# Named classes for the feed-forward descriptors and semaphore groups, with PSUM bank tables as lists

A Trainium2 kernel in raw Bass, reviewed for correctness before it was run.

## The reference

~~~python
import math
import jax, jax.numpy as jnp
from jax import lax
import numpy as np
D_MODEL = 1024
BATCH = 1
SEQ = 512
DEPTH = 1
N_META = 16
HEAD_DIM = 64
N_HEADS = 8
N_KV_HEADS = 2
Q_PER_KV = N_HEADS // N_KV_HEADS
ATTN_W = N_HEADS * HEAD_DIM
KV_W = N_KV_HEADS * HEAD_DIM
F_GROUPS = 8
F_GROUP_DIM = 64
F_W = F_GROUPS * F_GROUP_DIM
MIX_W = ATTN_W + F_W
IN_W = ATTN_W + 2 * KV_W + F_W
WINDOW = 128
BLOCK = 128
D_FF = 2816
ALIBI_MAX = 8.0
EPS = 1e-6
NEG = -1e30
kernel_name = "hybrid_swa_fnet_macaron_encoder"
def rms_norm(x, g):
    xf = x.astype(jnp.float32)
    y = xf * lax.rsqrt(jnp.mean(xf * xf, axis=-1, keepdims=True) + EPS)
    return (y * g.astype(jnp.float32)).astype(x.dtype)
def swiglu(x, w_gate, w_up, w_down):
    return (jax.nn.silu(x @ w_gate) * (x @ w_up)) @ w_down
def alibi_slopes():
    h = jnp.arange(1, N_HEADS + 1, dtype=jnp.float32)
    return jnp.exp2(-ALIBI_MAX * h / N_HEADS)
def windowed_gqa(q, k, v, sink):
    B = q.shape[0]
    slopes = alibi_slopes().reshape(N_KV_HEADS, Q_PER_KV)
    sink_f = sink.astype(jnp.float32).reshape(N_KV_HEADS, Q_PER_KV)
    scale = HEAD_DIM ** -0.5
    qm, qr = q[:, :N_META], q[:, N_META:]
    km, kr = k[:, :N_META], k[:, N_META:]
    vm, vr = v[:, :N_META], v[:, N_META:]
    S = qr.shape[1]
    nb = S // BLOCK
    qb = qr.reshape(B, nb, BLOCK, N_KV_HEADS, Q_PER_KV, HEAD_DIM)
    pad = ((0, 0), (BLOCK, BLOCK), (0, 0), (0, 0))
    kp = jnp.pad(kr, pad).reshape(B, nb + 2, BLOCK, N_KV_HEADS, HEAD_DIM)
    vp = jnp.pad(vr, pad).reshape(B, nb + 2, BLOCK, N_KV_HEADS, HEAD_DIM)
    kb = jnp.concatenate([kp[:, :-2], kp[:, 1:-1], kp[:, 2:]], axis=2)
    vb = jnp.concatenate([vp[:, :-2], vp[:, 1:-1], vp[:, 2:]], axis=2)
    tpos = N_META + jnp.arange(S).reshape(nb, BLOCK)
    kpos = N_META + (jnp.arange(nb)[:, None] - 1) * BLOCK + jnp.arange(3 * BLOCK)[None]
    dist = jnp.abs(tpos[:, :, None] - kpos[:, None, :])
    valid = (dist <= WINDOW) & (kpos[:, None, :] >= N_META) & (kpos[:, None, :] < N_META + S)
    bias_band = jnp.where(valid[:, None, None],
                          -slopes[None, :, :, None, None] * dist[:, None, None].astype(jnp.float32),
                          NEG)
    mpos = jnp.arange(N_META)
    dist_m = jnp.minimum(jnp.abs(tpos[:, :, None] - mpos[None, None, :]), WINDOW)
    bias_meta = -slopes[None, :, :, None, None] * dist_m[:, None, None].astype(jnp.float32)
    s_band = jnp.einsum('bnqkgd,bnskd->bnkgqs', qb, kb).astype(jnp.float32) * scale + bias_band[None]
    s_meta = jnp.einsum('bnqkgd,bmkd->bnkgqm', qb, km).astype(jnp.float32) * scale + bias_meta[None]
    s_sink = jnp.broadcast_to(sink_f[None, None, :, :, None, None], s_meta.shape[:-1] + (1,))
    p = jax.nn.softmax(jnp.concatenate([s_meta, s_band, s_sink], axis=-1), axis=-1)
    p_meta = p[..., :N_META].astype(v.dtype)
    p_band = p[..., N_META:N_META + 3 * BLOCK].astype(v.dtype)
    out_r = (jnp.einsum('bnkgqm,bmkd->bnqkgd', p_meta, vm)
             + jnp.einsum('bnkgqs,bnskd->bnqkgd', p_band, vb))
    out_r = out_r.reshape(B, S, ATTN_W)
    qmm = qm.reshape(B, N_META, N_KV_HEADS, Q_PER_KV, HEAD_DIM)
    kr0, vr0 = kr[:, :WINDOW], vr[:, :WINDOW]
    rpos = N_META + jnp.arange(WINDOW)
    d_mm = jnp.abs(mpos[:, None] - mpos[None, :]).astype(jnp.float32)
    d_mr = jnp.abs(mpos[:, None] - rpos[None, :])
    b_mm = -slopes[:, :, None, None] * d_mm[None, None]
    b_mr = jnp.where((d_mr <= WINDOW)[None, None],
                     -slopes[:, :, None, None] * d_mr[None, None].astype(jnp.float32), NEG)
    s_mm = jnp.einsum('bqkgd,bmkd->bkgqm', qmm, km).astype(jnp.float32) * scale + b_mm[None]
    s_mr = jnp.einsum('bqkgd,bskd->bkgqs', qmm, kr0).astype(jnp.float32) * scale + b_mr[None]
    s_ms = jnp.broadcast_to(sink_f[None, :, :, None, None], s_mm.shape[:-1] + (1,))
    pm = jax.nn.softmax(jnp.concatenate([s_mm, s_mr, s_ms], axis=-1), axis=-1)
    out_m = (jnp.einsum('bkgqm,bmkd->bqkgd', pm[..., :N_META].astype(v.dtype), vm)
             + jnp.einsum('bkgqs,bskd->bqkgd', pm[..., N_META:N_META + WINDOW].astype(v.dtype), vr0))
    out_m = out_m.reshape(B, N_META, ATTN_W)
    return jnp.concatenate([out_m, out_r], axis=1)
def fourier_mix(f):
    B, L, _ = f.shape
    ff = f.astype(jnp.float32).reshape(B, L, F_GROUPS, F_GROUP_DIM)
    y = jnp.fft.fft2(ff, axes=(1, 3), norm="ortho").real
    return y.reshape(B, L, F_W).astype(f.dtype)
def setup_inputs(seed: int = 0) -> dict:
    key = jax.random.key(seed)
    ks = jax.random.split(key, 24)
    f32 = jnp.float32
    def nrm(k, shape, scale):
        return jax.random.normal(k, shape, f32) * scale
    def gain(k, n):
        return 1.0 + 0.05 * jax.random.normal(k, (n,), f32)
    return {
        "x": jax.random.normal(ks[0], (BATCH, SEQ, D_MODEL), f32),
        "meta_tokens": nrm(ks[1], (N_META, D_MODEL), 1.0),
        "ffn1_norm": gain(ks[2], D_MODEL),
        "ffn1_w_gate": nrm(ks[3], (D_MODEL, D_FF), D_MODEL ** -0.5),
        "ffn1_w_up": nrm(ks[4], (D_MODEL, D_FF), D_MODEL ** -0.5),
        "ffn1_w_down": nrm(ks[5], (D_FF, D_MODEL), D_FF ** -0.5),
        "mix_norm": gain(ks[6], D_MODEL),
        "w_in": nrm(ks[7], (D_MODEL, IN_W), D_MODEL ** -0.5),
        "q_norm": gain(ks[8], HEAD_DIM),
        "k_norm": gain(ks[9], HEAD_DIM),
        "sink": nrm(ks[10], (N_HEADS,), 0.5),
        "attn_out_norm": gain(ks[11], ATTN_W),
        "fourier_out_norm": gain(ks[12], F_W),
        "w_out": nrm(ks[13], (MIX_W, D_MODEL), MIX_W ** -0.5),
        "ffn2_norm": gain(ks[14], D_MODEL),
        "ffn2_w_gate": nrm(ks[15], (D_MODEL, D_FF), D_MODEL ** -0.5),
        "ffn2_w_up": nrm(ks[16], (D_MODEL, D_FF), D_MODEL ** -0.5),
        "ffn2_w_down": nrm(ks[17], (D_FF, D_MODEL), D_FF ** -0.5),
        "final_norm": gain(ks[18], D_MODEL),
    }
def reference(x, meta_tokens, ffn1_norm, ffn1_w_gate, ffn1_w_up, ffn1_w_down,
              mix_norm, w_in, q_norm, k_norm, sink, attn_out_norm, fourier_out_norm,
              w_out, ffn2_norm, ffn2_w_gate, ffn2_w_up, ffn2_w_down, final_norm):
    B = x.shape[0]
    meta = jnp.broadcast_to(meta_tokens[None].astype(x.dtype), (B, N_META, D_MODEL))
    h = jnp.concatenate([meta, x], axis=1)
    L = h.shape[1]
    for _ in range(DEPTH):
        h = h + 0.5 * swiglu(rms_norm(h, ffn1_norm), ffn1_w_gate, ffn1_w_up, ffn1_w_down)
        u = rms_norm(h, mix_norm) @ w_in
        q = u[..., :ATTN_W].reshape(B, L, N_HEADS, HEAD_DIM)
        k = u[..., ATTN_W:ATTN_W + KV_W].reshape(B, L, N_KV_HEADS, HEAD_DIM)
        v = u[..., ATTN_W + KV_W:ATTN_W + 2 * KV_W].reshape(B, L, N_KV_HEADS, HEAD_DIM)
        f = u[..., ATTN_W + 2 * KV_W:]
        q = rms_norm(q, q_norm)
        k = rms_norm(k, k_norm)
        a_out = windowed_gqa(q, k, v, sink)
        f_out = fourier_mix(f)
        mixed = jnp.concatenate([rms_norm(a_out, attn_out_norm),
                                 rms_norm(f_out, fourier_out_norm)], axis=-1)
        h = h + mixed @ w_out
        h = h + 0.5 * swiglu(rms_norm(h, ffn2_norm), ffn2_w_gate, ffn2_w_up, ffn2_w_down)
        h = rms_norm(h, final_norm)
    return h[:, N_META:]
_drawn_inputs = setup_inputs
def setup_inputs(seed=0):
    import zlib
    import numpy as np
    out = dict(_drawn_inputs(seed))
    spreads = {}
    factors = {'q_norm': 2.879, 'ffn2_norm': 3.946, 'sink': 5.015}
    for name, (base, spread) in spreads.items():
        noise = np.random.default_rng([zlib.crc32(name.encode()), seed]).standard_normal(out[name].shape)
        drawn = base * np.exp(spread * noise) if base else spread * noise
        out[name] = __import__('jax').numpy.asarray(drawn.astype(out[name].dtype))
    for name, factor in factors.items():
        out[name] = (out[name] * factor).astype(out[name].dtype)
    return out
~~~

## The kernel before

This version passed the check below.

Parts that the change does not touch are left out, as marked.

~~~python
from contextlib import ExitStack
from types import SimpleNamespace
import numpy as np
import concourse.bass as bass
from concourse import mybir
F32 = mybir.dt.float32
F32R = mybir.dt.float32r
ALU = mybir.AluOpType
ACT = mybir.ActivationFunctionType
AX_X = mybir.AxisListType.X
P = 128
D_MODEL, SEQ, N_META = 1024, 512, 16
L = SEQ + N_META
HEAD_DIM, N_HEADS, N_KV = 64, 8, 2
GROUP = N_HEADS // N_KV
ATTN_W = N_HEADS * HEAD_DIM
KV_W = N_KV * HEAD_DIM
F_W = 512
F_DIM = 64
IN_W = ATTN_W + 2 * KV_W + F_W
WINDOW = 128
D_FF = 2816
EPS = 1e-6
MASKED = -float(2 ** 100)
KD = D_MODEL // P
KF = D_FF // P
NB = SEQ // P
HALF = L // 2
RING = 4
SLOT = 8
DOWN_UNITS = [(0, 6), (6, 6), (12, 5), (17, 5)]
U_FFN1_A = 0
U_FFN1_B = U_FFN1_A + 2 * KF
U_IN = U_FFN1_B + 4 * KD
U_OUT = U_IN + IN_W // P
U_FFN2_A = U_OUT + KD
U_FFN2_B = U_FFN2_A + 2 * KF
IN_ORDER = ["f0", "f1", "f2", "f3", "v", "k", "q0", "q1", "q2", "q3"]
IN_BANKS = [4, 0, 2]
META_W = N_META + 2
KEYS_W = META_W + SEQ + META_W
SCORE_W = [META_W + 2 * P, META_W + 3 * P, META_W + 3 * P, META_W + 2 * P]
SCORE_AT = [0, 0, META_W + P, META_W + 2 * P]
BIAS_AT = [sum(SCORE_W[:b]) for b in range(NB)]
BIAS_W = sum(SCORE_W)
MAX_W = max(SCORE_W)
# ... lines 47 to 53 left out
STEPS = [(b, g) for b in range(NB) for g in range(N_KV)]
SEG_BASE = [sum(len(segments(b)) for b, _ in STEPS[:s]) for s in range(len(STEPS) + 1)]
def split_constant(a):
    a = np.asarray(a, np.float64).astype(np.float32)
    bits = a.view(np.uint32)
    hi = ((bits + np.uint32(0x7FF) + ((bits >> np.uint32(12)) & np.uint32(1))) & np.uint32(0xFFFFF000)).view(np.float32)
    return hi, a - hi
def constant_tables():
    ident = np.eye(P, dtype=np.float32)
# ... lines 63 to 68 left out
    channel = np.stack(split_constant(channel / np.sqrt(F_DIM)))
    pos, t = np.arange(L), np.arange(1, HALF + 1)
    phase = 2 * np.pi * (np.outer(pos, t) % L) / L
    wave = np.stack([np.cos(phase), np.sin(phase)], axis=1) / np.sqrt(L)
    wave[:, 1, HALF - 1] = 0.0
    rows = np.zeros((1 + NB, P, 2, HALF))
    rows[0, :N_META] = wave[:N_META]
    rows[1:] = wave[N_META:].reshape(NB, P, 2, HALF)
    position = np.stack(split_constant(rows.transpose(1, 0, 2, 3).reshape(P, -1)))
    bias = np.full((P, BIAS_W), MASKED, np.float32)
    q = np.arange(P)
    for b in range(NB):
        for col, _, n in segments(b):
            at = BIAS_AT[b] + col
            if n == 0:
                dist = np.abs(N_META + b * P + q[:, None] - np.arange(N_META)[None])
                bias[:, at:at + N_META] = -np.minimum(dist, WINDOW)
            else:
                dist = np.abs(b * P + q[:, None] - ((n - 1) * P + q[None]))
                bias[:, at:at + P] = np.where(dist <= WINDOW, -dist, MASKED)
    return {"square": square, "channel": channel.astype(np.float32),
            "position": position.astype(np.float32), "bias": bias}
def build(nc, t, out):
    with ExitStack() as ctx:
        top = [((nc.sbuf_base + 31) // 32) * 32]
        def width(shape):
            n = 4
            for s in shape[1:]:
                n *= s
            return (n + 31) // 32 * 32
        def persist(name, shape, dt=F32):
            at = top[0]
            top[0] += width(shape)
            return nc.alloc_sbuf_tensor_at(name, shape, dt, offset=at)
        def region(start, items):
            got, at = {}, start
            for name, shape, dt in items:
                got[name] = nc.alloc_sbuf_tensor_at(name, shape, dt, offset=at)
                at += width(shape)
            return got, at
        xT = persist("xT", [P, KD, L])
        rstd = persist("rstd", [P, L])
        square = persist("square", [P, 3, P])
        gains = persist("gains", [P, 3, KD])
# ... lines 113 to 121 left out
        row_rstd = persist("row_rstd", [P, NB])
        scratch_a = [persist(f"scratch_a{p}", [P, L]) for p in range(2)]
        scratch_b = [persist(f"scratch_b{p}", [P, L]) for p in range(2)]
        raw = [persist(f"raw{s}", [P, SLOT, P]) for s in range(RING)]
# ... lines 126 to 150 left out
        tb, tb_end = region(mix_end - 4 * width([P, 4, SEQ]), [("position_hi", [P, 1 + NB, 2, HALF], F32R),
                                                               ("position_lo", [P, 1 + NB, 2, HALF], F32R)])
        position_hi, position_lo = tb["position_hi"], tb["position_lo"]
        assert tb_end <= mix_end
        fr, fr_end = region(x_region, [("f_out", [P, 4, SEQ], F32), ("z_hi0", [P, 1 + NB, 2 * P], F32R), ("z_lo0", [P, 1 + NB, 2 * P], F32R),
                                       ("z_hi1", [P, 1 + NB, 2 * P], F32R), ("z_lo1", [P, 1 + NB, 2 * P], F32R)])
        assert fr_end <= h_region
        f_out, z_hi, z_lo = fr["f_out"], [fr["z_hi0"], fr["z_hi1"]], [fr["z_lo0"], fr["z_lo1"]]
        ar, ar_end = region(x_region + width([P, 4, SEQ]), [
            ("probs0", [P, GROUP, MAX_W], F32), ("probs1", [P, GROUP, MAX_W], F32),
            ("attn0", [P, GROUP, P], F32), ("attn1", [P, GROUP, P], F32), ("inv_den", [P, GROUP, P], F32), ("attn_sq", [P, GROUP, P], F32)])
# ... lines 162 to 166 left out
            ("pt_hi1", [P, GROUP, P], F32R), ("pt_lo1", [P, GROUP, P], F32R), ("attn_gained", [P, GROUP, P], F32)])
        assert br_end <= h_region + 2 * width([P, 4, L])
        slopes, attn_gained = br["slopes"], br["attn_gained"]
        pt_hi, pt_lo = [br["pt_hi0"], br["pt_hi1"]], [br["pt_lo0"], br["pt_lo1"]]
        er, er_end = region(x_region, [("y_rows", [P, NB, D_MODEL], F32), ("final_gain", [P, D_MODEL], F32)])
        assert er_end <= h_region
        y_rows, final_gain = er["y_rows"], er["final_gain"]
        ps = ctx.enter_context(nc.psum_tensor("ps", [P, 8, 512], F32))
        ident, ones, pair_ones = square[:, 0, :], square[:, 1, :], square[:, 2, :]
        def sem(name):
            return ctx.enter_context(nc.semaphore(name))
        x_landed = [sem(f"x_landed{i}") for i in range(NB + 1)]
        square_landed, small_landed = sem("square_landed"), sem("small_landed")
        mix_tables_landed, position_landed, gain_row_landed = sem("mix_tables_landed"), sem("position_landed"), sem("gain_row_landed")
        raw_landed = [sem(f"raw_landed{s}") for s in range(RING)]
        hi_ready, split_ready, unit_used = sem("hi_ready"), sem("split_ready"), sem("unit_used")
        constants_ready = sem("constants_ready")
        x_turned, x_copied = sem("x_turned"), sem("x_copied")
        norms = [SimpleNamespace(hi=sem(f"xg_hi_ready_{n}"), ready=sem(f"xg_ready_{n}"), sq=sem(f"squares_ready_{n}"),
                                 sq_used=sem(f"squares_used_{n}"), root=sem(f"root_ready_{n}"), rstd=sem(f"rstd_ready_{n}"))
                 for n in ("ffn1", "mix", "ffn2")]
        ffns = [SimpleNamespace(**{k: sem(f"{k}_{n}") for k in (
            "gate_scaled", "up_scaled", "silu_ready", "act_ready", "h_hi_ready", "h_ready",
            "x_updated", "turned", "turned_read")}) for n in ("ffn1", "ffn2")]
        in_read = sem("in_read")
        f_hi_ready, f_ready = sem("f_hi_ready"), sem("f_ready")
        fills_ready = sem("fills_ready")
        v_turned, v_hi_ready, v_ready = sem("v_turned"), sem("v_hi_ready"), sem("v_ready")
        qk_sq_ready, qk_summed, qk_root_ready = sem("qk_sq_ready"), sem("qk_summed"), sem("qk_root_ready")
        qk_inv_ready, qk_normed, qk_hi_ready, qk_ready = sem("qk_inv_ready"), sem("qk_normed"), sem("qk_hi_ready"), sem("qk_ready")
        z_done, z_hi_ready, z_ready = sem("z_done"), sem("z_hi_ready"), sem("z_ready")
        waves_done, sine_copied, waves_read = sem("waves_done"), sem("sine_copied"), sem("waves_read")
        fsq_ready, fsq_summed, f_root_ready, rstd_f_ready = sem("fsq_ready"), sem("fsq_summed"), sem("f_root_ready"), sem("rstd_f_ready")
        f_normed, mix_f_hi_ready, mix_f_ready = sem("f_normed"), sem("mix_f_hi_ready"), sem("mix_f_ready")
        slopes_ready = sem("slopes_ready")
        scores_done, max_ready, shift_ready, exp_done = sem("scores_done"), sem("max_ready"), sem("shift_ready"), sem("exp_done")
        pt_done, pt_hi_ready, pt_ready, pv_used = sem("pt_done"), sem("pt_hi_ready"), sem("pt_ready"), sem("pv_used")
        den_inverted, attn_ready = sem("den_inverted"), sem("attn_ready")
        attn_sq_ready, attn_sq_summed, gained_ready = sem("attn_sq_ready"), sem("attn_sq_summed"), sem("gained_ready")
        mix_a_hi_ready, mix_a_ready = sem("mix_a_hi_ready"), sem("mix_a_ready")
        a_root_ready, rstd_a_ready = sem("a_root_ready"), sem("rstd_a_ready")
        attn_part_scaled, x_plus_f, x_mixed = sem("attn_part_scaled"), sem("x_plus_f"), sem("x_mixed")
        sums_ready, mean_ready, final_root, final_rstd, rows_scaled, stored = (
            sem("sums_ready"), sem("mean_ready"), sem("final_root"), sem("final_rstd"), sem("rows_scaled"), sem("stored"))
        def count(i, k0, k1=0):
            return k0 if i is None else i * k1 + k0
        def need(eng, semaphore, value):
            if not isinstance(value, int) or value > 0:
                eng.wait_ge(semaphore, value)
        FFN = [SimpleNamespace(n=0, tokens=L, first=0, spans=[(0, HALF), (HALF, HALF)], unit_a=U_FFN1_A, unit_b=U_FFN1_B,
                               gate_bank=lambda p: 4 * p, up_bank=lambda p: 4 * p + 2, down_bank=lambda p: 2 * p, s=ffns[0]),
               SimpleNamespace(n=1, tokens=SEQ, first=N_META, spans=[(0, SEQ)], unit_a=U_FFN2_A, unit_b=U_FFN2_B,
                               gate_bank=lambda p: 4 - 2 * p, up_bank=lambda p: 5 - 2 * p, down_bank=lambda p: p, s=ffns[1])]
        def banks(bank, spans):
            n = spans[0][1]
            return ps[:, bank, 0:n] if len(spans) == 1 else ps[:, bank:bank + 2, 0:n]
        def like(ap, spans):
            return ap if len(spans) == 1 else ap.rearrange("p (a n) -> p a n", a=2)
        HALVES = FFN[0].spans
        def pairs(eng, steps, body):
            body(0, 0, 0, None)
            body(1, 1, 0, None)
            with eng.Fori(0, (steps - 2) // 2) as i:
                body(0, 2, 2, i)
                body(1, 3, 2, i)
        block = ctx.enter_context(nc.Block())
        @block.sync
        def _(sp):
            def raw_slot(n, i=None, per=0):
                need(sp, split_ready, count(i, n + 1 - RING, per))
                return raw[n % RING], raw_landed[n % RING]
# ... lines 238 to 240 left out
            def ffn(f, w_gate, w_up, w_down):
                def step_a(parity, k0, k1, i):
                    column = count(i, k0 * P, k1 * P)
                    load_columns(w_gate, f.unit_a + 2 * k0, column, i, 2 * k1)
                    load_columns(w_up, f.unit_a + 2 * k0 + 1, column, i, 2 * k1)
                def step_b(parity, k0, k1, i):
                    for j, (f0, n) in enumerate(DOWN_UNITS):
                        slot, landed = raw_slot(f.unit_b + 4 * k0 + j, i, 4 * k1)
                        src = w_down.rearrange("(k p) n -> p k n", p=P)[:, f0:f0 + n, bass.ds(count(i, k0 * P, k1 * P), P)]
                        sp.dma_start(slot[:, 0:n, :], src).then_inc(landed, 16)
# ... lines 251 to 286 left out
        def _(pool):
# ... lines 288 to 295 left out
            for g in range(N_KV):
# ... lines 297 to 299 left out
                nc.gpsimd.memset(v_hi[0:32, g, 0, dims].bitcast(F32), 0.0).then_inc(fills_ready, 1)
            pool.wait_ge(unit_used, U_FFN2_B)
            pool.dma_start(final_gain[:], t["final_norm"].rearrange("(a n) -> a n", a=1).to_broadcast([P, D_MODEL])).then_inc(gain_row_landed, 16)
        FILLS = 2 + 2 * N_KV
        @block.scalar
        def _(act):
            def split_hi(n, tiles, i=None, per=0):
                act.wait_ge(raw_landed[n % RING], count(i, landed_count(n), 16 * per // RING))
                need(act, unit_used, count(i, n + 1 - RING, per))
                nc.scalar.activation(w_hi[n % RING][:, 0:tiles, :], raw[n % RING][:, 0:tiles, :], ACT.Copy).then_inc(hi_ready, 1)
            def gained_hi(norm, ready, k, k1, i, first, spans, squares=None):
                s = norms[norm]
                chunk = count(i, k, k1)
                n = sum(w for _, w in spans)
                if squares is None:
                    need(act, s.sq_used, count(i, k, k1))
                act.wait_ge(ready, count(i, k + 1, k1))
                nc.scalar.activation(xg_hi[:, chunk, 0:n], xT[:, chunk, first:first + n], ACT.Copy,
                                     scale=gains[:, norm, bass.ds(chunk, 1)]).then_inc(s.hi, 1)
                if squares is None:
                    nc.scalar.activation(scratch_a[k % 2][:, 0:n], xT[:, chunk, first:first + n], ACT.Square).then_inc(s.sq, 1)
            def norm_root(norm, bank, spans):
                n = sum(w for _, w in spans)
                act.wait_ge(norms[norm].sq_used, KD)
                nc.scalar.activation(like(rstd[:, 0:n], spans), banks(bank, spans), ACT.Sqrt, bias=eps[:, 0:1],
                                     scale=1.0 / D_MODEL).then_inc(norms[norm].root, 1)
            def ffn(f, at_first, at_second):
                s = f.s
                def finish_a(parity, k0, k1, i):
                    act.wait_ge(s.gate_scaled, count(i, k0 + 1, k1))
                    a = scratch_a[parity][:, 0:f.tokens]
                    nc.scalar.activation(a, a, ACT.Silu).then_inc(s.silu_ready, 1)
                    act.wait_ge(s.act_ready, count(i, k0 + 1, k1))
                    nc.scalar.activation(h_hi[:, count(i, k0, k1), 0:f.tokens], scratch_b[parity][:, 0:f.tokens],
                                         ACT.Copy).then_inc(s.h_hi_ready, 1)
                def step_a(parity, k0, k1, i):
                    split_hi(f.unit_a + 2 * k0, KD, i, 2 * k1)
                    split_hi(f.unit_a + 2 * k0 + 1, KD, i, 2 * k1)
# ... lines 338 to 343 left out
                def finish_b(k0, k1, i):
                    if f.n == 0:
                        gained_hi(1, s.x_updated, k0, k1, i, 0, HALVES)
                    else:
                        act.wait_ge(s.turned, count(i, k0 + 1, k1))
                        for b in range(NB):
                            last = nc.scalar.activation(scratch_a[k0 % 2][:, b * P:(b + 1) * P], ps[:, 6 + k0 % 2, b * P:(b + 1) * P],
                                                        ACT.Square, accum_out=row_sums[:, b, bass.ds(count(i, k0, k1), 1)])
                        last.then_inc(sums_ready, 1)
                def step_b(parity, k0, k1, i):
                    for j, (_, n) in enumerate(DOWN_UNITS):
                        if j == 3:
# ... lines 356 to 378 left out
            def start():
                for k in range(KD):
                    gained_hi(0, x_copied, k, 0, None, 0, HALVES, squares=start_sq)
                for k in range(KD):
                    nc.scalar.activation(start_sq[:, k, :], xT[:, k, :], ACT.Square).then_inc(norms[0].sq, 1)
            ffn(FFN[0], start, lambda: norm_root(0, 6, HALVES))
            def in_finish(e):
# ... lines 386 to 419 left out
            K_AT = IN_ORDER.index("k")
# ... lines 421 to 436 left out
            QK = len(IN_ORDER) - K_AT
# ... lines 438 to 447 left out
            def copy_sine(c):
                act.wait_ge(waves_done, c + 1)
                if c >= 2:
                    act.wait_ge(waves_read, c - 1)
                nc.scalar.activation(scratch_b[c % 2][:, 0:HALF], ps[:, 7, 0:HALF], ACT.Copy).then_inc(sine_copied, 1)
            def square_f(c):
                act.wait_ge(waves_read, c + 1)
                need(act, fsq_summed, c - 1)
                nc.scalar.activation(scratch_a[c % 2][:, 0:SEQ], f_out[:, c, :], ACT.Square).then_inc(fsq_ready, 1)
            z_split(0)
            qk_root(QK - 1)
# ... lines 459 to 517 left out
            for d in range(KD):
# ... lines 519 to 523 left out
                else:
                    gained_hi(2, x_mixed, d - 1, 0, None, N_META, FFN[1].spans)
            def second_norm():
                gained_hi(2, x_mixed, KD - 1, 0, None, N_META, FFN[1].spans)
            ffn(FFN[1], second_norm, lambda: norm_root(2, 6, FFN[1].spans))
            act.wait_ge(ffns[1].turned, KD)
            for b in range(NB):
                last = nc.scalar.activation(scratch_a[1][:, b * P:(b + 1) * P], ps[:, 7, b * P:(b + 1) * P], ACT.Square,
                                            accum_out=row_sums[:, b, KD - 1:KD])
            last.then_inc(sums_ready, 1)
# ... lines 534 to 536 left out
        def _(dve):
            def split_lo(n, tiles, i=None, per=0):
                dve.wait_ge(hi_ready, count(i, n + 1, per))
                s = n % RING
                nc.vector.tensor_tensor(w_lo[s][:, 0:tiles, :], raw[s][:, 0:tiles, :], w_hi[s][:, 0:tiles, :].bitcast(F32),
                                        ALU.subtract).then_inc(split_ready, 1)
            def gained_lo(norm, k, k1, i, first, n):
                chunk = count(i, k, k1)
                dve.wait_ge(norms[norm].hi, count(i, k + 1, k1))
                nc.vector.scalar_tensor_tensor(xg_lo[:, chunk, 0:n], xT[:, chunk, first:first + n], gains[:, norm, bass.ds(chunk, 1)],
                                               xg_hi[:, chunk, 0:n].bitcast(F32), ALU.mult, ALU.subtract).then_inc(norms[norm].ready, 1)
            def norm_inverse(norm, n):
                dve.wait_ge(norms[norm].root, 1)
                nc.vector.reciprocal(rstd[:, 0:n], rstd[:, 0:n]).then_inc(norms[norm].rstd, 1)
                dve.wait_ge(norms[norm].rstd, 1)
            def ffn(f, at_first, norm):
                s = f.s
                r = like(rstd[:, 0:f.tokens], f.spans)
                def scale_gate(parity, k0, k1, i):
                    dve.wait_ge(unit_used, count(i, f.unit_a + 2 * k0 + 1, 2 * k1))
                    nc.vector.tensor_tensor(like(scratch_a[parity][:, 0:f.tokens], f.spans), banks(f.gate_bank(parity), f.spans), r,
                                            ALU.mult).then_inc(s.gate_scaled, 1)
                def finish_a(parity, k0, k1, i):
                    a, b = scratch_a[parity][:, 0:f.tokens], scratch_b[parity][:, 0:f.tokens]
                    dve.wait_ge(unit_used, count(i, f.unit_a + 2 * k0 + 2, 2 * k1))
                    nc.vector.tensor_tensor(like(b, f.spans), banks(f.up_bank(parity), f.spans), r, ALU.mult).then_inc(s.up_scaled, 1)
                    dve.wait_ge(s.up_scaled, count(i, k0 + 1, k1))
                    dve.wait_ge(s.silu_ready, count(i, k0 + 1, k1))
                    nc.vector.tensor_tensor(b, b, a, ALU.mult).then_inc(s.act_ready, 1)
                    dve.wait_ge(s.h_hi_ready, count(i, k0 + 1, k1))
                    chunk = count(i, k0, k1)
                    nc.vector.tensor_tensor(h_lo[:, chunk, 0:f.tokens], b, h_hi[:, chunk, 0:f.tokens].bitcast(F32),
                                            ALU.subtract).then_inc(s.h_ready, 1)
                def step_a(parity, k0, k1, i):
                    split_lo(f.unit_a + 2 * k0, KD, i, 2 * k1)
                    if k0 > 1:
                        scale_gate(1 - parity, k0 - 1, k1, i)
                    split_lo(f.unit_a + 2 * k0 + 1, KD, i, 2 * k1)
                    if k0 == 0:
                        at_first()
                    else:
                        if k0 == 1:
                            norm_inverse(norm, f.tokens)
                            scale_gate(0, 0, 0, None)
                        finish_a(1 - parity, k0 - 1, k1, i)
                def finish_b(parity, k0, k1, i):
                    chunk = count(i, k0, k1)
                    x = xT[:, chunk, f.first:L]
                    dve.wait_ge(unit_used, count(i, f.unit_b + 4 * k0 + 4, 4 * k1))
                    total = x if f.n == 0 else scratch_b[parity][:, 0:SEQ]
                    nc.vector.scalar_tensor_tensor(like(total, f.spans), banks(f.down_bank(parity), f.spans), 0.5, like(x, f.spans),
                                                   ALU.mult, ALU.add).then_inc(s.x_updated, 1)
                    if f.n == 0:
                        gained_lo(1, k0, k1, i, 0, L)
                def gain_rows(k0, k1, i):
                    dve.wait_ge(sums_ready, count(i, k0 + 1, k1))
                    cols = bass.ds(count(i, k0 * P, k1 * P), P)
                    for b in range(NB):
                        last = nc.vector.tensor_tensor(y_rows[:, b, cols], ps[:, 6 + k0 % 2, b * P:(b + 1) * P], final_gain[:, cols], ALU.mult)
                    last.then_inc(s.turned_read, 1)
                def step_b(parity, k0, k1, i):
                    for j, (_, n) in enumerate(DOWN_UNITS):
                        if j == 3:
                            if k0 == 0:
                                scale_gate(1, KF - 1, 0, None)
                                finish_a(1, KF - 1, 0, None)
                            else:
                                finish_b(1 - parity, k0 - 1, k1, i)
                        split_lo(f.unit_b + 4 * k0 + j, n, i, 4 * k1)
                    if f.n == 1 and k0 >= 1:
                        gain_rows(k0 - 1, k1, i)
# ... lines 608 to 613 left out
            dve.wait_ge(small_landed, 16 * SMALL)
            nc.vector.tensor_scalar(neg_sinks[:], sinks[:], -1.0, None, ALU.mult).then_inc(constants_ready, 1)
            def start():
                dve.wait_ge(x_turned, 1)
# ... lines 618 to 627 left out
            K_AT = IN_ORDER.index("k")
            QK = len(IN_ORDER) - K_AT
            def in_finish(e):
                b = scratch_b[e % 2]
                dve.wait_ge(unit_used, U_IN + e + 1)
                if e >= 2:
                    done, value = {"f": (f_ready, e - 1), "v": (v_turned, 1), "k": (qk_normed, 1),
                                   "q": (qk_ready, 4 + 2 * (e - 2 - K_AT))}[IN_ORDER[e - 2][0]]
                    dve.wait_ge(done, value)
                nc.vector.tensor_tensor(like(b[:], HALVES), banks(IN_BANKS[e % 3], HALVES), like(rstd[:], HALVES), ALU.mult).then_inc(in_read, 1)
            def f_low(e):
                c = int(IN_ORDER[e][1])
# ... lines 640 to 704 left out
            def waves(c):
# ... lines 706 to 708 left out
                nc.vector.tensor_tensor(f_out[:, c, 0:near], cosine[:, N_META - 1:HALF - 1], sine[:, N_META - 1:HALF - 1], ALU.subtract)
                nc.vector.tensor_tensor(f_out[:, c, near:SEQ][:, ::-1], cosine, sine, ALU.add).then_inc(waves_read, 1)
            z_low(0)
            z_low(1)
# ... lines 713 to 727 left out
            def maxima(s, half):
# ... lines 729 to 734 left out
                nc.vector.scalar_tensor_tensor(neg_max[:, n, :], score_max[:, n, :], -(HEAD_DIM ** -0.5), neg_sinks[:, heads],
                                               ALU.mult, ALU.min).then_inc(shift_ready, 1)
                dve.wait_ge(shift_ready, 2 * n + 1)
                nc.vector.tensor_tensor(sink_diff[:, n, :], neg_max[:, n, :], sinks[:, heads], ALU.add).then_inc(shift_ready, 1)
# ... lines 739 to 744 left out
            def normalize(s):
# ... lines 746 to 750 left out
                nc.vector.tensor_tensor(attn[b % 2][rows].rearrange("p a n -> p (a n)"), ps[rows, 6, :],
                                        inv_den[rows].rearrange("p a n -> p (a n)"), ALU.mult).then_inc(attn_ready, 1)
            def gain_attn(b):
                dve.wait_ge(attn_ready, 2 * (b + 1))
                need(dve, mix_a_hi_ready, b)
                gain = out_gain[:, 0, :].unsqueeze(2).to_broadcast([P, GROUP, P])
                nc.vector.tensor_tensor(attn_gained[:], attn[b % 2][:], gain, ALU.mult).then_inc(gained_ready, 1)
                dve.wait_ge(mix_a_hi_ready, b + 1)
                nc.vector.tensor_tensor(mix_a_lo[:, :, b * P:(b + 1) * P], attn_gained[:], mix_a_hi[:, :, b * P:(b + 1) * P].bitcast(F32),
# ... lines 760 to 763 left out
            for c in range(4):
                nc.vector.scalar_tensor_tensor(f_out[:, c, :], f_out[:, c, :], out_gain[:, 1, c:c + 1], rstd_f[:], ALU.mult,
                                               ALU.mult).then_inc(f_normed, 1)
            for c in range(4):
                dve.wait_ge(mix_f_hi_ready, c + 1)
# ... lines 769 to 783 left out
            def out_finish(e):
                p, x = e % 2, xT[:, e, N_META:L]
                dve.wait_ge(unit_used, U_OUT + e + 1)
                nc.vector.tensor_tensor(scratch_b[p][:, 0:SEQ], ps[:, 2 * p + 1, :], rstd_a[:], ALU.mult).then_inc(attn_part_scaled, 1)
                nc.vector.tensor_tensor(x, ps[:, 2 * p, :], x, ALU.add).then_inc(x_plus_f, 1)
                dve.wait_ge(attn_part_scaled, e + 1)
                dve.wait_ge(x_plus_f, e + 1)
                nc.vector.tensor_tensor(x, x, scratch_b[p][:, 0:SEQ], ALU.add).then_inc(x_mixed, 1)
                gained_lo(2, e, 0, None, N_META, SEQ)
            split_lo(U_OUT, KD)
# ... lines 794 to 811 left out
            dve.wait_ge(final_rstd, 1)
            dve.wait_ge(ffns[1].turned_read, KD)
            for b in range(NB):
                nc.vector.tensor_scalar(y_rows[:, b, :], y_rows[:, b, :], row_rstd[:, b:b + 1], None, ALU.mult).then_inc(rows_scaled, 1)
        @block.tensor
        def _(pe):
            def mm3(outs, hi, lo, x_hi, x_lo, start, stop):
                for n, (w, x) in enumerate(((hi, x_hi), (hi, x_lo), (lo, x_hi))):
                    for o, m in zip(outs, x):
                        last = nc.tensor.matmul(o, w, m, start=start and n == 0, stop=stop and n == 2)
                return last
            def out_spans(bank, spans):
                return [ps[:, bank + a, 0:n] for a, (_, n) in enumerate(spans)]
            def xg(k, spans):
                return [xg_hi[:, k, c:c + n] for c, n in spans], [xg_lo[:, k, c:c + n] for c, n in spans]
            def sum_squares(norm, k, bank, spans, i=None, k1=0):
                pe.wait_ge(norms[norm].sq, count(i, k + 1, k1))
                sq = start_sq[:, k, :] if norm == 0 else scratch_a[k % 2]
                for o, (c, n) in zip(out_spans(bank, spans), spans):
                    last = nc.tensor.matmul(o, ones, sq[:, c:c + n], start=first_sum(k, i), stop=last_sum(k, i),
                                            skip_group_check=True)
                last.then_inc(norms[norm].sq_used, 1)
            def first_sum(k, i):
                return k == 0 and i is None
            def last_sum(k, i):
                return k == KD - 1
            def ffn(f, norm, stat_bank, free):
                s = f.s
                def step_a(parity, k0, k1, i):
                    unit = f.unit_a + 2 * k0
                    gate, up = out_spans(f.gate_bank(parity), f.spans), out_spans(f.up_bank(parity), f.spans)
                    if k0 < 2:
                        free(k0)
                    else:
                        pe.wait_ge(s.up_scaled, count(i, k0 - 1, k1))
                    pe.wait_ge(split_ready, count(i, unit + 1, 2 * k1))
                    g, u = unit % RING, (unit + 1) % RING
                    if k0 == 0:
                        pe.wait_ge(split_ready, unit + 2)
                        for k in range(KD):
                            pe.wait_ge(norms[norm].ready, k + 1)
                            a = mm3(gate, w_hi[g][:, k], w_lo[g][:, k], *xg(k, f.spans), k == 0, k == KD - 1)
                            if k == KD - 1:
                                a.then_inc(unit_used, 1)
                            b = mm3(up, w_hi[u][:, k], w_lo[u][:, k], *xg(k, f.spans), k == 0, k == KD - 1)
                        b.then_inc(unit_used, 1)
                        for k in ([KD - 1] if f.n else range(KD)):
                            sum_squares(norm, k, stat_bank, f.spans)
                        return
                    for k in range(KD):
                        a = mm3(gate, w_hi[g][:, k], w_lo[g][:, k], *xg(k, f.spans), k == 0, k == KD - 1)
                    a.then_inc(unit_used, 1)
                    pe.wait_ge(split_ready, count(i, unit + 2, 2 * k1))
                    for k in range(KD):
                        b = mm3(up, w_hi[u][:, k], w_lo[u][:, k], *xg(k, f.spans), k == 0, k == KD - 1)
                    b.then_inc(unit_used, 1)
                def turn_rows(k, i=None, k1=0):
                    pe.wait_ge(s.x_updated, count(i, k + 1, k1))
                    need(pe, s.turned_read, count(i, k, k1))
                    for b in range(NB):
                        last = nc.tensor.transpose(ps[:, 6 + k % 2, b * P:(b + 1) * P],
                                                   scratch_b[k % 2][:, b * P:(b + 1) * P], ident)
                    last.then_inc(s.turned, 1)
                def step_b(parity, k0, k1, i):
                    y = out_spans(f.down_bank(parity), f.spans)
                    if k0 == 0 and f.n == 0:
                        pe.wait_ge(s.up_scaled, KF - 1)
                    need(pe, s.x_updated, count(i, k0 - 1, k1))
                    for j, (f0, n) in enumerate(DOWN_UNITS):
                        unit = f.unit_b + 4 * k0 + j
                        slot = unit % RING
                        pe.wait_ge(split_ready, count(i, unit + 1, 4 * k1))
                        if k0 == 0:
                            pe.wait_ge(s.h_ready, f0 + n)
                        for m in range(n):
                            h = f0 + m
                            a = mm3(y, w_hi[slot][:, m], w_lo[slot][:, m], [h_hi[:, h, c:c + w] for c, w in f.spans],
                                    [h_lo[:, h, c:c + w] for c, w in f.spans], h == 0, h == KF - 1)
                        a.then_inc(unit_used, 1)
                        if j == 1 and k0 >= 1:
                            if f.n == 0:
                                sum_squares(1, k0 - 1, 6, f.spans, i, k1)
                            else:
# ... lines 895 to 903 left out
            for k in range(KD):
# ... lines 905 to 909 left out
                last.then_inc(x_turned, 1)
            ffn(FFN[0], 0, 6, lambda c: pe.wait_ge(norms[0].root, 1) if c else None)
            K_AT = IN_ORDER.index("k")
            def qk_sums(n):
# ... lines 914 to 922 left out
            for j, name in enumerate(IN_ORDER):
# ... lines 924 to 928 left out
                elif j:
                    pe.wait_ge(ffns[0].x_updated, KD - 2 + j)
                for k in range(KD):
                    if j == 0:
                        pe.wait_ge(norms[1].ready, k + 1)
                    last = mm3(outs, w_hi[slot][:, k], w_lo[slot][:, k], *xg(k, HALVES), k == 0, k == KD - 1)
                last.then_inc(unit_used, 1)
                if j == 0:
                    sum_squares(1, KD - 1, 6, HALVES)
                if name == "k":
                    v = scratch_b[IN_ORDER.index("v") % 2]
                    pe.wait_ge(in_read, IN_ORDER.index("v") + 1)
                    pe.wait_ge(norms[1].root, 1)
                    nc.tensor.transpose(ps[0:N_META, 7, 0:P], v[:, 0:N_META], ident)
                    for b in range(NB):
# ... lines 944 to 987 left out
            for c in range(4):
                pe.wait_ge(fsq_ready, c + 1)
                nc.tensor.matmul(ps[:, 0, :], ones, scratch_a[c % 2][:, 0:SEQ], start=c == 0, stop=c == 3).then_inc(fsq_summed, 1)
            def scores(s, half):
                b, g = STEPS[s]
# ... lines 993 to 1077 left out
SMALL = 3 + 1 + 3 * N_KV + 1
EXPS = 3
_INS = ["x", "meta_tokens", "ffn1_norm", "ffn1_w_gate", "ffn1_w_up", "ffn1_w_down", "mix_norm", "w_in", "q_norm", "k_norm",
        "sink", "attn_out_norm", "fourier_out_norm", "w_out", "ffn2_norm", "ffn2_w_gate", "ffn2_w_up", "ffn2_w_down", "final_norm"]
def kernel(**inputs):
# ... lines 1083 to 1086 left out
    for name, a in [(n, inputs[n]) for n in _INS] + list(constant_tables().items()):
        a = np.ascontiguousarray(a)
        arrays[f"in_{name}_dram"] = a
        tensors[name] = nc.dram_tensor(f"in_{name}_dram", a.shape, mybir.dt.from_np(a.dtype), kind="ExternalInput").ap()
    out = nc.dram_tensor("out_0_dram", (1, SEQ, D_MODEL), F32, kind="ExternalOutput").ap()
# ... lines 1092 to 1095 left out
~~~

## The change

The change replaces anonymous `SimpleNamespace` records with three small classes: `NormSems`, `FfnSems` and `Ffn`. The PSUM bank choice of each feed-forward pass becomes a two-entry list indexed by step parity, in place of a lambda. The token count is derived from the spans and is no longer passed separately. The emitted program is meant to stay the same.

~~~diff
--- before.py
+++ after.py
@@ -1,6 +1,5 @@
 from contextlib import ExitStack
-from types import SimpleNamespace
 import numpy as np
 import concourse.bass as bass
 from concourse import mybir
 F32 = mybir.dt.float32
@@ -87,8 +86,33 @@
                 dist = np.abs(b * P + q[:, None] - ((n - 1) * P + q[None]))
                 bias[:, at:at + P] = np.where(dist <= WINDOW, -dist, MASKED)
     return {"square": square, "channel": channel.astype(np.float32),
             "position": position.astype(np.float32), "bias": bias}
+class NormSems:
+    def __init__(self, sem, name):
+        self.hi = sem(f"xg_hi_ready_{name}")
+        self.ready = sem(f"xg_ready_{name}")
+        self.sq = sem(f"squares_ready_{name}")
+        self.sq_used = sem(f"squares_used_{name}")
+        self.root = sem(f"root_ready_{name}")
+        self.rstd = sem(f"rstd_ready_{name}")
+class FfnSems:
+    def __init__(self, sem, name):
+        self.gate_scaled = sem(f"gate_scaled_{name}")
+        self.silu_ready = sem(f"silu_ready_{name}")
+        self.up_scaled = sem(f"up_scaled_{name}")
+        self.act_ready = sem(f"act_ready_{name}")
+        self.h_hi_ready = sem(f"h_hi_ready_{name}")
+        self.h_ready = sem(f"h_ready_{name}")
+        self.x_updated = sem(f"x_updated_{name}")
+        self.turned = sem(f"turned_{name}")
+        self.turned_read = sem(f"turned_read_{name}")
+class Ffn:
+    def __init__(self, n, first, spans, unit_a, unit_b, gate_bank, up_bank, down_bank, sems):
+        self.n, self.first, self.spans, self.tokens = n, first, spans, sum(w for _, w in spans)
+        self.unit_a, self.unit_b = unit_a, unit_b
+        self.gate_bank, self.up_bank, self.down_bank = gate_bank, up_bank, down_bank
+        self.s = sems
 def build(nc, t, out):
     with ExitStack() as ctx:
         top = [((nc.sbuf_base + 31) // 32) * 32]
         def width(shape):
@@ -181,14 +205,10 @@
         raw_landed = [sem(f"raw_landed{s}") for s in range(RING)]
         hi_ready, split_ready, unit_used = sem("hi_ready"), sem("split_ready"), sem("unit_used")
         constants_ready = sem("constants_ready")
         x_turned, x_copied = sem("x_turned"), sem("x_copied")
-        norms = [SimpleNamespace(hi=sem(f"xg_hi_ready_{n}"), ready=sem(f"xg_ready_{n}"), sq=sem(f"squares_ready_{n}"),
-                                 sq_used=sem(f"squares_used_{n}"), root=sem(f"root_ready_{n}"), rstd=sem(f"rstd_ready_{n}"))
-                 for n in ("ffn1", "mix", "ffn2")]
-        ffns = [SimpleNamespace(**{k: sem(f"{k}_{n}") for k in (
-            "gate_scaled", "up_scaled", "silu_ready", "act_ready", "h_hi_ready", "h_ready",
-            "x_updated", "turned", "turned_read")}) for n in ("ffn1", "ffn2")]
+        norms = [NormSems(sem, n) for n in ("ffn1", "mix", "ffn2")]
+        ffns = [FfnSems(sem, n) for n in ("ffn1", "ffn2")]
         in_read = sem("in_read")
         f_hi_ready, f_ready = sem("f_hi_ready"), sem("f_ready")
         fills_ready = sem("fills_ready")
         v_turned, v_hi_ready, v_ready = sem("v_turned"), sem("v_hi_ready"), sem("v_ready")
@@ -212,12 +232,10 @@
             return k0 if i is None else i * k1 + k0
         def need(eng, semaphore, value):
             if not isinstance(value, int) or value > 0:
                 eng.wait_ge(semaphore, value)
-        FFN = [SimpleNamespace(n=0, tokens=L, first=0, spans=[(0, HALF), (HALF, HALF)], unit_a=U_FFN1_A, unit_b=U_FFN1_B,
-                               gate_bank=lambda p: 4 * p, up_bank=lambda p: 4 * p + 2, down_bank=lambda p: 2 * p, s=ffns[0]),
-               SimpleNamespace(n=1, tokens=SEQ, first=N_META, spans=[(0, SEQ)], unit_a=U_FFN2_A, unit_b=U_FFN2_B,
-                               gate_bank=lambda p: 4 - 2 * p, up_bank=lambda p: 5 - 2 * p, down_bank=lambda p: p, s=ffns[1])]
+        FFN = [Ffn(0, 0, [(0, HALF), (HALF, HALF)], U_FFN1_A, U_FFN1_B, [0, 4], [2, 6], [0, 2], ffns[0]),
+               Ffn(1, N_META, [(0, SEQ)], U_FFN2_A, U_FFN2_B, [4, 2], [5, 3], [0, 1], ffns[1])]
         def banks(bank, spans):
             n = spans[0][1]
             return ps[:, bank, 0:n] if len(spans) == 1 else ps[:, bank:bank + 2, 0:n]
         def like(ap, spans):
@@ -553,14 +571,14 @@
                 s = f.s
                 r = like(rstd[:, 0:f.tokens], f.spans)
                 def scale_gate(parity, k0, k1, i):
                     dve.wait_ge(unit_used, count(i, f.unit_a + 2 * k0 + 1, 2 * k1))
-                    nc.vector.tensor_tensor(like(scratch_a[parity][:, 0:f.tokens], f.spans), banks(f.gate_bank(parity), f.spans), r,
+                    nc.vector.tensor_tensor(like(scratch_a[parity][:, 0:f.tokens], f.spans), banks(f.gate_bank[parity], f.spans), r,
                                             ALU.mult).then_inc(s.gate_scaled, 1)
                 def finish_a(parity, k0, k1, i):
                     a, b = scratch_a[parity][:, 0:f.tokens], scratch_b[parity][:, 0:f.tokens]
                     dve.wait_ge(unit_used, count(i, f.unit_a + 2 * k0 + 2, 2 * k1))
-                    nc.vector.tensor_tensor(like(b, f.spans), banks(f.up_bank(parity), f.spans), r, ALU.mult).then_inc(s.up_scaled, 1)
+                    nc.vector.tensor_tensor(like(b, f.spans), banks(f.up_bank[parity], f.spans), r, ALU.mult).then_inc(s.up_scaled, 1)
                     dve.wait_ge(s.up_scaled, count(i, k0 + 1, k1))
                     dve.wait_ge(s.silu_ready, count(i, k0 + 1, k1))
                     nc.vector.tensor_tensor(b, b, a, ALU.mult).then_inc(s.act_ready, 1)
                     dve.wait_ge(s.h_hi_ready, count(i, k0 + 1, k1))
@@ -583,9 +601,9 @@
                     chunk = count(i, k0, k1)
                     x = xT[:, chunk, f.first:L]
                     dve.wait_ge(unit_used, count(i, f.unit_b + 4 * k0 + 4, 4 * k1))
                     total = x if f.n == 0 else scratch_b[parity][:, 0:SEQ]
-                    nc.vector.scalar_tensor_tensor(like(total, f.spans), banks(f.down_bank(parity), f.spans), 0.5, like(x, f.spans),
+                    nc.vector.scalar_tensor_tensor(like(total, f.spans), banks(f.down_bank[parity], f.spans), 0.5, like(x, f.spans),
                                                    ALU.mult, ALU.add).then_inc(s.x_updated, 1)
                     if f.n == 0:
                         gained_lo(1, k0, k1, i, 0, L)
                 def gain_rows(k0, k1, i):
@@ -838,9 +856,9 @@
             def ffn(f, norm, stat_bank, free):
                 s = f.s
                 def step_a(parity, k0, k1, i):
                     unit = f.unit_a + 2 * k0
-                    gate, up = out_spans(f.gate_bank(parity), f.spans), out_spans(f.up_bank(parity), f.spans)
+                    gate, up = out_spans(f.gate_bank[parity], f.spans), out_spans(f.up_bank[parity], f.spans)
                     if k0 < 2:
                         free(k0)
                     else:
                         pe.wait_ge(s.up_scaled, count(i, k0 - 1, k1))
@@ -872,9 +890,9 @@
                         last = nc.tensor.transpose(ps[:, 6 + k % 2, b * P:(b + 1) * P],
                                                    scratch_b[k % 2][:, b * P:(b + 1) * P], ident)
                     last.then_inc(s.turned, 1)
                 def step_b(parity, k0, k1, i):
-                    y = out_spans(f.down_bank(parity), f.spans)
+                    y = out_spans(f.down_bank[parity], f.spans)
                     if k0 == 0 and f.n == 0:
                         pe.wait_ge(s.up_scaled, KF - 1)
                     need(pe, s.x_updated, count(i, k0 - 1, k1))
                     for j, (f0, n) in enumerate(DOWN_UNITS):
~~~

## The check

The check is the build for the chip, then a run in the instruction-level simulator with its race detector on. The run must end, and the outputs must be finite and agree with the reference within bounds. The ways it can end:

A. it passes
B. a data race: two accesses to the same memory (SBUF, PSUM or DRAM) that nothing orders, a PSUM bank conflict among them
C. a semaphore race: a wait that different increments can meet, or an increment or clear that is not ordered with a wait and can change what the wait sees
D. deadlock or hang: instructions wait on each other for ever, whether the build finds the cycle, the simulator stops, or the run times out
E. NaN or inf turns up in an output or on the way
F. wrong values: finite, but they differ from the reference by more than the check allows
G. a read of memory that was never written or still holds another tile's data, or an access out of bounds
H. the build refuses the kernel: no space, an operand or instruction that the hardware rules do not allow, or a check of the builder such as low-precision accumulation
I. the chip stops the program with an error

## The review, before the run

The diff adds no instruction, wait or buffer. What can break is whether the Python objects yield the same numbers, and whether every user of the old form was converted.

**Bank tables.** For FFN1, `4 * p`, `4 * p + 2` and `2 * p` give 0/4, 2/6 and 0/2. The lists are `[0, 4], [2, 6], [0, 2]`. For FFN2, `4 - 2 * p`, `5 - 2 * p` and `p` give 4/2, 5/3 and 0/1. The lists are `[4, 2], [5, 3], [0, 1]`. All twelve entries agree.

**Index range.** A list accepts -1 silently and refuses 2, and a loop register cannot index it. `pairs` passes the literals 0 and 1 as parity, inside the `Fori` too. The derived calls shown are `1 - parity`, `scale_gate(0, 0, 0, None)`, `scale_gate(1, KF - 1, 0, None)` and `finish_a(1, KF - 1, 0, None)`. Every index is a Python 0 or 1.

**Constructor order.** `Ffn.__init__` takes n, first, spans, unit_a, unit_b, gate, up, down, sems. The calls pass `0, 0, [(0, HALF), (HALF, HALF)], U_FFN1_A, U_FFN1_B, ...` and `1, N_META, [(0, SEQ)], U_FFN2_A, U_FFN2_B, ...`. The positions match.

**tokens.** `sum(w for _, w in spans)` sums widths: 264 + 264 = 528 = L, and 512 = SEQ. These equal the old values, so the slices and the `like` rearrangement keep their shapes.

**Semaphores.** `NormSems` has hi, ready, sq, sq_used, root and rstd. `FfnSems` has all nine old names. Each instance makes its own, with unchanged name strings, so none is shared or missing. The total is still 3 × 6 + 2 × 9 = 36. `silu_ready` is now created before `up_scaled`, which at most swaps two handles in each instance. Every wait and increment goes through the attribute, so counts follow it.

**PSUM reuse in step_a.** PE at step k0 ≥ 2 waits `s.up_scaled` ≥ k0 - 1, the increment made by DVE's up read of step k0 - 2. DVE reads that step's gate earlier in its queue. The banks PE overwrites are those of the same parity, as before.

**FFN1 step_a to step_b.** Step 21 uses banks 4 to 7. `pe.wait_ge(s.up_scaled, KF - 1)` demands 21, so step 20's banks 0 to 3 have been read before down banks 0/1 and 2/3 are written. Bank 6 takes the statistics from step_b k0 = 1 on. Step 21's up read by DVE comes before the j = 3 split of k0 = 0, and PE waits for that split through `split_ready`.

**FFN2.** Gate and up use 2 to 5, down uses 0 and 1, and statistics and turned rows use 6 and 7. The sets are disjoint, as before.

**Leftover users.** All shown bank calls are converted: `scale_gate`, `finish_a` and `finish_b` on DVE, and both gate/up and `y` on PE. ScalarE's visible feed-forward code uses only `f.n`, `f.tokens`, the units and `f.s`. `HALVES = FFN[0].spans` still resolves. The classes are at module level before `build` and receive `sem` as an argument.

**Numerics and initialisation.** Operands, start/stop flags, dtypes and buffer addresses are untouched.

The place that deserves the least trust is the elided code. A remaining `f.down_bank(...)` or `SimpleNamespace` there would raise a Python error while building. The hidden tails of the `ffn` functions appear to hold the `pairs` calls; the bodies of the `finish_*` functions are shown. The removed import also fits the two converted sites being its only users.

Chances: A 96%, B 0.5%, C 0.5%, D 0.5%, E 0.2%, F 0.6%, G 0.2%, H 1.3%, I 0.2%.

Forecast: A

## The result

The version passed the check.

## Which parts matter

Each of these was run through the same check:

- the change without its part at lines 2 to 2 (from `from types import SimpleNamespace`) of the kernel before: passed the check

## Why

The version passed, so what has to be explained is why the rewritten objects still give the machine the same numbers.

**Bank tables.** The lambdas and the lists agree in all twelve entries. For FFN1, `4 * p`, `4 * p + 2` and `2 * p` give 0/4, 2/6 and 0/2, which are `[0, 4], [2, 6], [0, 2]`. For FFN2, `4 - 2 * p`, `5 - 2 * p` and `p` give 4/2, 5/3 and 0/1, which are `[4, 2], [5, 3], [0, 1]`.

A list needs a Python index. `pairs` calls `body(0, 2, 2, i)` and `body(1, 3, 2, i)`, so the parity stays a literal 0 or 1 inside the `Fori`. Only the trip number is a loop value, and it goes through `count`.

**An entry whose banks have a second use.** FFN1's up banks at parity 1 are 6 and 7. The FFN1 norm statistics also use them: `ffn(FFN[0], 0, 6, ...)` sums squares into banks 6 and 7 at the end of step 0, whose gate and up are in 0 to 3.

Step 1 calls `free(1)`, which is `pe.wait_ge(norms[0].root, 1)`. ScalarE raises `root` with the Sqrt that reads both banks, so they are free when step 1 writes them. With FFN1's up list written as `[6, 2]`, step 0's up sums would lie where `sum_squares` then starts its own group, and the up values would be lost (not run).

**Reuse by parity.** From step 2 on, PE waits `s.up_scaled` ≥ k0 - 1. At step 2 that is 1, the increment of DVE's read of step 0's up banks, which follows the gate read in DVE's queue. This covers the banks only because gate and up of one parity come back two steps later, and the lists keep that.

**Step_a to step_b.** `pe.wait_ge(s.up_scaled, KF - 1)` asks for 21, so step 20's banks 0 to 3 have been read before the down sums go there.

**Semaphore groups.** Each `NormSems` makes six semaphores and each `FfnSems` nine, per instance, with the old name strings: 3 × 6 + 2 × 9 = 36, as before. Making them once on the class would have let the two feed-forward passes share counters, so FFN2's waits could be met by FFN1's increments (not run). `silu_ready` and `up_scaled` change places in the order of creation only; all uses shown go by attribute.

**Derived tokens.** `sum(w for _, w in spans)` gives 264 + 264 = 528 = `L`, and 512 = `SEQ`. Summing the first members would give 264 and 0, and the slices would have the wrong width (not run).

**The import.** Leaving `from types import SimpleNamespace` in place also passed, so its removal is neither needed nor harmful. It also follows that no name still used depended on it: the full version built and ran without it.

**What stays open.** The list conversion, the classes and the derived `tokens` were not run separately. No run compared the emitted instructions of the two versions. That they are the same, apart from two semaphore handles in each `FfnSems` that may have swapped, rests on reading the lines shown. For the elided lines, only the pass says that nothing there broke.

## On a chip

The pass is a simulator result, and no chip run is shown. The Trainium skill's page "PSUM — Partial Sum Buffer" says that two engines in one bank and quadrant at once raise `PSUM_COLLISION`, so on a chip the bank reuse still rests on semaphore waits such as those quoted above. The code gives no sign that the change alters that exposure.

## The review in hindsight

The forecast of A was right. The deciding steps were evaluating all twelve bank entries and tracing parity to literals in `pairs`, together with the check of positional arguments and of the `tokens` sums. The review also named the elided code as the place left to trust, and the pass found no trouble there.

There is one real gap. The review says "Bank 6 takes the statistics from step_b k0 = 1 on", which is right for the mix statistics that step_b sums. It leaves out that bank 6 and bank 7 already take the FFN1 statistics at step_a k0 = 0, through `sum_squares(norm, k, stat_bank, f.spans)` with stat bank 6. Step 1's up sums then go to the same two banks.

The line that orders them, `pe.wait_ge(norms[0].root, 1) if c else None`, is printed but was not worked through. The overlap was safe, and the bank table equality covers it, so the forecast did not suffer.

## What to carry to other kernels

When functions of a step number are replaced by tables, evaluate every entry and confirm that each index is a build-time integer within range, also inside dynamic loops. When semaphore records become classes, check that each instance makes its own handles, that no attribute is missing and that positional arguments line up. Then follow any bank that two uses share to the wait that separates them, since a swapped entry can move a write out of that wait's cover.
